# A change to a kernel

A Trainium2 kernel in Tile. Each change is traced through the code before it is run; then its result is given, and at the end why.

## The inputs

From the reference program:

~~~python
D_MODEL = 1024
BATCH = 1
SEQ = 256
DEPTH = 1
MEM_LEN = 256
CHUNK = 64
ML_HEADS = 4
ML_DV = D_MODEL // ML_HEADS
ML_DQK = ML_DV // 2
ML_QK_W = ML_HEADS * ML_DQK
ML_V_W = ML_HEADS * ML_DV
GDN_DK = 128
GDN_DV = 128
GDN_QK_HEADS = D_MODEL // GDN_DK
GDN_V_HEADS = 2 * GDN_QK_HEADS
GDN_QK_W = GDN_QK_HEADS * GDN_DK
GDN_V_W = GDN_V_HEADS * GDN_DV
GDN_CONV_CH = 2 * GDN_QK_W + GDN_V_W
CONV_K = 4
XA_HEADS = 4
XA_DH = D_MODEL // XA_HEADS
N_EXPERTS = 32
TOP_K = 4
D_EXPERT = D_MODEL
SWIGLU_LIMIT = 7.0
SWIGLU_ALPHA = 1.702
MOE_BLOCK = 256
DN_ALPHA = (2 * DEPTH) ** 0.25
DN_BETA = (8 * DEPTH) ** -0.25
LN_EPS = 1e-5
RMS_EPS = 1e-6
IN_SPLITS = (ML_QK_W, ML_QK_W, ML_V_W, ML_V_W, 2 * ML_HEADS,
             GDN_CONV_CH, GDN_V_W, GDN_V_HEADS, GDN_V_HEADS, D_MODEL, D_MODEL)
IN_W = sum(IN_SPLITS)
kernel_name = 'hybrid_mlstm_gdn_xattn_moe_deepnorm'
~~~

The reference program's inputs, by name, type and shape:

~~~text
x: float32 [1, 256, 1024]
mem: float32 [1, 256, 1024]
ln_in_g: float32 [1024]
ln_in_b: float32 [1024]
w_in: float32 [1, 1024, 11304]
ml_gate_bias: float32 [1, 8]
ml_norm_g: float32 [1, 1024]
gdn_conv_w: float32 [1, 4, 4096]
gdn_a_log: float32 [1, 16]
gdn_dt_bias: float32 [1, 16]
gdn_norm_g: float32 [1, 128]
w_branch_ml: float32 [1, 1024, 1024]
w_branch_gdn: float32 [1, 2048, 1024]
w_mix_out: float32 [1, 1024, 1024]
ln1_g: float32 [1, 1024]
ln1_b: float32 [1, 1024]
xa_wq: float32 [1, 1024, 1024]
xa_wk: float32 [1, 1024, 1024]
xa_wv: float32 [1, 1024, 1024]
xa_wo: float32 [1, 1024, 1024]
ln2_g: float32 [1, 1024]
ln2_b: float32 [1, 1024]
w_router: float32 [1, 1024, 32]
b_router: float32 [1, 32]
w_gu: float32 [1, 32, 1024, 2048]
b_gu: float32 [1, 32, 2048]
w_dn: float32 [1, 32, 1024, 1024]
b_dn: float32 [1, 32, 1024]
ln3_g: float32 [1, 1024]
ln3_b: float32 [1, 1024]
~~~

## The kernel

This version passes the check below. Parts that the changes do not touch are left out, as marked.

~~~python
from contextlib import ExitStack
import concourse.bass as bass
import concourse.tile as tile
from concourse import mybir
from concourse._compat import with_exitstack
F32 = mybir.dt.float32
F32R = mybir.dt.float32r
BF16 = mybir.dt.bfloat16
I32 = mybir.dt.int32
U32 = mybir.dt.uint32
AF = mybir.ActivationFunctionType
OP = mybir.AluOpType
AX = mybir.AxisListType
PSUM = bass.MemoryType.PSUM
DRAM = bass.MemoryType.DRAM
S = 256
D = 1024
KT = 8
CH = 64
NCH = S // CH
HQ = 8
HV = 16
MH = 4
NE = 32
CAP = 64
ALPHA = 2.0 ** 0.25
NEG = -1.0e30
RING = 20
ORD = "vmvvmvvmvvmvmmmm"
JY = 2
FILL = ["", "", "0", "gu", ""]
IY = 4
KD = (1, 1)
KQ = ((0, 1), (1, 1), (2, 1), (0, 0), (3, 1), (1, 0), (2, 0), (3, 0))
DS = 6
LN1Y = 2
GM_PRE = 3
R0 = 2
LY = 2
LY0 = 2
LY1 = 1
RY = [1, 0, 1, 2, 1, 1]
LK = 2
# ... lines 44 to 46 left out
    def __init__(self, w2d, r0, c0, x, tm=False, first=True, last=True, evac=None, before=None, after=None):
        self.w2d, self.r0, self.c0, self.x, self.tm = w2d, r0, c0, x, tm
        self.first, self.last, self.evac, self.before, self.after = first, last, evac, before, after
        self.ps, self.half_evac = None, None
@with_exitstack
def tile_layer(ctx: ExitStack, tc: tile.TileContext, A, out, stop=None):
# ... lines 53 to 57 left out
    const = ctx.enter_context(tc.tile_pool(name="const", bufs=1))
    keep = ctx.enter_context(tc.tile_pool(name="keep", bufs=1))
    dram = ctx.enter_context(tc.tile_pool(name="dram", bufs=1, space=DRAM))
    pctx = ctx.enter_context(ExitStack())
    psum = pctx.enter_context(tc.tile_pool(name="psum", bufs=1, space=PSUM))
    sm = ctx.enter_context(tc.tile_pool(name="small", bufs=2))
    rctx = ctx.enter_context(ExitStack())
    wpool = rctx.enter_context(tc.tile_pool(name="wpool", bufs=1, side="right"))
    act1 = rctx.enter_context(tc.tile_pool(name="act1", bufs=6, side="right"))
    tmp = rctx.enter_context(tc.tile_pool(name="tmp", bufs=9, side="right"))
    lctx = ctx.enter_context(ExitStack())
    act2 = lctx.enter_context(tc.tile_pool(name="act2", bufs=9))
    mk_pool = lctx.enter_context(tc.tile_pool(name="mix_small", bufs=1))
    def ps_proj(name):
        return psum.tile([128, 512], F32, name=name, tag="pp", bufs=3)
    def ps_misc(name):
        return psum.tile([128, 512], F32, name=name, tag="pt", bufs=5)
    def a1(shape, dt, name):
        return act1.tile(shape, dt, name=name, tag="a1")
    def a2(shape, dt, name):
        return act2.tile(shape, dt, name=name, tag="a2")
    def t2(shape, name, dt=F32):
        return tmp.tile(shape, dt, name=name, tag="t2")
    def bcast_row(dst, ap1d):
        nc.gpsimd.dma_start(dst, bass.AP(tensor=ap1d.tensor, offset=ap1d.offset, ap=[[0, 128], [1, D]]))
    def dump(t):
        nc.sync.dma_start(out[0].rearrange("(t p) d -> p t d", p=128), t)
    blocks = []
    sides = []
    def load(b, by_cols=False):
        b.raw = wpool.tile([128, KT, 256], F32, name="w_raw", tag="w_raw", bufs=2)
        b.hi, b.lo = [], []
        for c in range(2 if by_cols else 0):
            cs = slice(c * 128, (c + 1) * 128)
            nc.sync.dma_start(b.raw[:, :, cs],
                              b.w2d[b.r0:b.r0 + D, b.c0 + c * 128:b.c0 + (c + 1) * 128].rearrange("(k p) c -> p k c", p=128))
        for kh in range(0 if by_cols else 2):
            r0 = b.r0 + kh * 512
            nc.sync.dma_start(b.raw[:, 4 * kh:4 * kh + 4],
                              b.w2d[r0:r0 + 512, b.c0:b.c0 + 256].rearrange("(k p) c -> p k c", p=128))
    def split_part(b, c):
        if b.tm:
            shape, raw = [128, 4, 256], b.raw[:, 4 * c:4 * c + 4]
        else:
            shape, raw = [128, KT, 128], b.raw[:, :, c * 128:(c + 1) * 128]
        sp = wpool.tile([128, 2] + shape[1:], F32R, name="w_sp", tag="w_sp", bufs=4)
        hi, lo = sp[:, 0], sp[:, 1]
        nc.scalar.copy(hi, raw)
        nc.vector.tensor_sub(lo, raw, hi)
        b.hi.append(hi)
        b.lo.append(lo)
    def half(b, c, ks=None):
        xh, xl = b.x
        if b.ps is None:
            if b.last and not b.half_evac:
                b.ps = ps_proj("ps_proj").rearrange("p (c t) -> p c t", c=2)
            else:
# ... lines 115 to 117 left out
        for k in ks or range(KT):
            st, sp = b.first and k == 0, b.last and k == KT - 1
            if b.tm:
                wh, wl = b.hi[k // 4][:, k % 4], b.lo[k // 4][:, k % 4]
# ... lines 122 to 129 left out
    def step_sides():
        for g in list(sides):
            try:
                next(g)
            except StopIteration:
                sides.remove(g)
    def drain(g):
        if g in sides:
            for _ in g:
                pass
            sides.remove(g)
    def spawn(g):
        sides.append(g)
        try:
            next(g)
        except StopIteration:
            sides.remove(g)
        return g
    def run_blocks(seq, ahead=()):
        full = list(seq) + list(ahead)
        def get(i):
            return full[i] if i < len(full) else None
        prev = None
        for i, b in enumerate(seq):
            for c in range(2):
                if c == 0:
                    for j in (i, i + 1, i + 2):
                        nb = get(j)
                        if nb is not None and not hasattr(nb, "raw"):
                            load(nb)
                    while len(b.hi) < 2:
                        split_part(b, len(b.hi))
                nb = get(i + 1)
                while nb is not None and len(nb.hi) < (2 if nb.tm else c + 1):
                    split_part(nb, len(nb.hi))
                if c == 0 and b.before:
                    b.before()
                if not b.first and c == 0:
                    b.ps = full[i - 1].ps if i else prev_ps
                half(b, c)
                step_sides()
                if c == 0 and prev is not None and prev.last and prev.evac:
                    spawn(prev.evac(prev.ps))
                    prev = None
                if b.half_evac:
                    b.half_evac(b.ps[c], c)
            prev = b
        if prev is not None and prev.evac:
            spawn(prev.evac(prev.ps))
    def evac_now(gen):
        for _ in gen:
            pass
    ident = const.tile([128, 128], F32, name="ident")
    imj = const.tile([128, 128], F32, name="imj")
    nc.gpsimd.iota(imj, pattern=[[1, 128]], base=0, channel_multiplier=-1, allow_small_or_imprecise_dtypes=True)
    nc.vector.tensor_scalar(ident, imj, 0.0, None, op0=OP.is_equal)
    ones = const.tile([128, 128], F32, name="ones")
    nc.vector.memset(ones, 1.0)
    eps_ln = const.tile([128, 1], F32, name="eps_ln")
    nc.vector.memset(eps_ln, 1e-5)
    eps_rms = const.tile([128, 1], F32, name="eps_rms")
    nc.vector.memset(eps_rms, 1e-6)
    mt = a1([128, 2, D], F32, "mem_t")
    for c in range(2):
        for t in range(2):
            nc.sync.dma_start(mt[:, t, c * 512:(c + 1) * 512], mem2[t * 128:(t + 1) * 128, c * 512:(c + 1) * 512])
    hres = keep.tile([128, 2, D], F32, name="hres")
    def affine_col(dst, src, g, b, on_act):
        if on_act:
            nc.scalar.activation(dst, src, AF.Identity, bias=b, scale=g)
        else:
            nc.vector.tensor_scalar(dst, src, g, b, op0=OP.mult, op1=OP.add)
    def transpose_split(src, hi, lo, gb=None):
        for kp in range(KT // 2):
# ... lines 204 to 208 left out
            h = ps
            if gb is not None:
                h = t2([128, 2, S], "hT")
                for k in range(2):
# ... lines 213 to 217 left out
    def gen_affine(gb, g, b, n):
        bcast_row(gb[:, 0], g)
        bcast_row(gb[:, 1], b)
        for _ in range(n):
            yield
        for t in range(2):
            yield
            nc.vector.tensor_mul(hres[:, t], hres[:, t], gb[:, 0])
            yield
            nc.vector.tensor_add(hres[:, t], hres[:, t], gb[:, 1])
    def small_params():
        P = {}
# ... lines 230 to 232 left out
        rb = P["rb"] = mk_pool.tile([128, 2], F32, name="rb")
        nc.gpsimd.memset(rb, 0.0)
        def col(dst, ap, off, n, step):
            nc.gpsimd.dma_start(dst, bass.AP(tensor=ap.tensor, offset=ap.offset + off, ap=[[step, n], [1, 1]]))
# ... lines 237 to 241 left out
        P["smif"] = mk_pool.tile([128, KT, 8], F32, name="smif")
        P["sgab"] = mk_pool.tile([128, KT, 32], F32, name="sgab")
# ... lines 244 to 251 left out
    P = small_params()
# ... lines 253 to 256 left out
    mask128 = mk_pool.tile([128, 128], F32, name="mask128")
    nc.vector.tensor_scalar(mask128, imj, 0.0, NEG, op0=OP.is_lt, op1=OP.mult)
    mask_t = mk_pool.tile([128, CH], F32, name="mask_t")
    mask_n = mk_pool.tile([128, CH], F32, name="mask_n")
# ... lines 261 to 264 left out
    sel_m = mk_pool.tile([MH, MH, 128], F32, name="sel_m")
    nc.vector.tensor_copy(sel_m, ident[:MH, :MH][:, :, None].to_broadcast([MH, MH, 128]))
    sel_p = a2([16, HQ, 2, 64], F32, "sel_p")
    r16 = mk_pool.tile([16, 2, HQ], F32, name="r16")
    nc.vector.tensor_copy(r16, ident[:16, :16].rearrange("r (p h) -> r p h", p=2))
    nc.vector.tensor_copy(sel_p, r16.rearrange("r p h -> r h p")[:, :, :, None].to_broadcast([16, HQ, 2, 64]))
    rst = mk_pool.tile([96, 2, 3, HQ], F32, name="rst")
# ... lines 272 to 274 left out
    sgn = mk_pool.tile([128, 1], F32, name="sgn")
# ... lines 276 to 288 left out
    kT_d = dram.tile([128, KT * S], F32, name="kT_d")
    C = {}
    def gen_ln_in():
        st = sm.tile([128, 2, 2, 6], F32, name="ln_st0")
        mv = sm.tile([128, 2, 4], F32, name="ln_mv0")
        for _ in range(LY0):
            yield
        for t in range(2):
            for i in range(2):
                nc.vector.bn_stats(st[:, t, i], hres[:, t, i * 512:(i + 1) * 512])
            nc.vector.bn_aggr(mv[:, t, 0:2], st[:, t])
        nc.scalar.activation(mv[:, :, 2], mv[:, :, 1], AF.Sqrt, bias=eps_ln)
        nc.vector.reciprocal(mv[:, :, 3], mv[:, :, 2])
        for _ in range(LY1):
            yield
        for t in range(2):
            nc.vector.tensor_scalar(hres[:, t], hres[:, t], mv[:, t, 0:1], mv[:, t, 3:4], op0=OP.subtract, op1=OP.mult)
        pg = ps_misc("ps_gbin")
        nc.tensor.transpose(pg[:, :16], P["gb_r"], ident[:16, :16])
        gbc = mk_pool.tile([128, 16], F32, name="gbc_in")
        nc.vector.tensor_copy(gbc, pg[:, :16])
        for _ in range(LY):
            yield
        for i, _ in enumerate(transpose_split(hres, hT_hi, hT_lo, gbc)):
            if i % LK == LK - 1:
                yield
    def ev_xk(u):
        def f(ps):
            nc.scalar.copy(kT_sp[:, 2 * u:2 * u + 2], ps)
            if u == 3:
                nc.gpsimd.dma_start(kT_d, kT_sp.rearrange("p k t -> p (k t)"))
            return
            yield
        return f
    def gen_rows0():
        fac = C["fac"] = mk_pool.tile([128, 1], F32, name="fac")
# ... lines 325 to 331 left out
        cw = C["cw"] = mk_pool.tile([128, 4, 32], F32, name="cw")
        nc.vector.tensor_copy(cw, pv[:, 0:128].rearrange("p (j t) -> p j t", j=4))
        ng = C["ng"] = mk_pool.tile([128, 9], F32, name="ng")
# ... lines 335 to 337 left out
    def gen_rows():
# ... lines 339 to 344 left out
        stack = C["stack"] = mk_pool.tile([96, S], F32, name="stack")
        nc.vector.memset(stack, 0.0)
        L = slice(64, 112)
        R = a2([128, 8, S], F32, "row_tmp")
        rows, sp_u, sp_w, sp_l, cum, dmul = (R[:, i] for i in range(6))
        li = R[0:MH, 6]
        bcum = R[0:MH, 7]
        nc.vector.tensor_scalar(rows[L], ps[L, :S], rb[L, 0:1], sgn[L], op0=OP.add, op1=OP.mult)
        nc.vector.tensor_scalar(li, ps[0:4, :S], rb[0:4, 0:1], None, op0=OP.add)
        nc.scalar.activation(sp_w[L], rows[L], AF.Abs)
        nc.scalar.activation(sp_u[L], sp_w[L], AF.Exp, scale=-1.0)
        nc.vector.memset(dmul, 1.0)
        for c in range(NCH):
            nc.vector.memset(dmul[96:128, c * CH:c * CH + 1], 0.0)
        nc.vector.tensor_scalar(sp_w[L], sp_u[L], 1.0, None, op0=OP.add)
        for _ in range(RY[0]):
            yield
        nc.scalar.activation(sp_l[L], sp_w[L], AF.Ln)
        nc.vector.scalar_tensor_tensor(sp_u[L], sp_w[L], 1.0, sp_u[L], op0=OP.subtract, op1=OP.subtract)
        nc.vector.reciprocal(sp_w[L], sp_w[L])
        for _ in range(RY[1]):
# ... lines 366 to 372 left out
        for _ in range(RY[2]):
# ... lines 374 to 378 left out
        for _ in range(RY[3]):
# ... lines 380 to 386 left out
        gcol = C["gcol"] = mk_pool.tile([128, NCH, 3, HQ], F32, name="gcol")
        nc.vector.tensor_copy(gcol, pg)
        edec = C["edec"] = mk_pool.tile([128, NCH, HQ], F32, name="edec")
        nc.vector.tensor_sub(edec, gcol[:, :, 2], gcol[:, :, 0])
        nc.scalar.activation(edec, edec, AF.Exp)
        egam = C["egam"] = mk_pool.tile([128, NCH, HQ], F32, name="egam")
        nc.scalar.activation(egam, gcol[:, :, 0], AF.Exp)
        for _ in range(RY[4]):
# ... lines 395 to 398 left out
        mc = C["mc"] = mk_pool.tile([MH, S], F32, name="mc")
# ... lines 400 to 402 left out
        for _ in range(RY[5]):
# ... lines 404 to 413 left out
        egt = C["egt"] = mk_pool.tile([128, NCH, HV], F32, name="egt")
        nc.scalar.activation(egt, pe1, AF.Exp)
        mflo = C["mflo"] = mk_pool.tile([128, 2, MH], F32, name="mflo")
        nc.scalar.activation(mflo, pc[:, :, 1], AF.Exp, scale=-1.0)
        mcol = C["mcol"] = mk_pool.tile([128, 2, MH], F32, name="mcol")
# ... lines 419 to 443 left out
    ss = mk_pool.tile([128, NCH, 16], F32, name="ss")
    sel16 = mk_pool.tile([128, 31], F32, name="sel16")
    nc.gpsimd.memset(sel16, 0.0)
    nc.gpsimd.memset(sel16[:, 15:16], 1.0)
    b2 = mk_pool.tile([128, NCH, HQ], F32, name="b2")
    begam = mk_pool.tile([128, NCH, HQ], F32, name="begam")
    rbeta = mk_pool.tile([128, NCH, HQ], F32, name="rbeta")
    def conv_taps(ps, ch0):
        cw = C["cw"]
        y = t2([128, 2, S], "cv_y")
        for c in range(2):
            nc.scalar.activation(y[:, c], ps[:, c], AF.Copy, scale=cw[:, 3, ch0 + c:ch0 + c + 1])
        for j in range(1, 4):
            for c in range(2):
                nc.vector.scalar_tensor_tensor(y[:, c, j:], ps[:, c, :S - j], cw[:, 3 - j, ch0 + c:ch0 + c + 1],
                                               y[:, c, j:], op0=OP.mult, op1=OP.add)
        return y
# ... lines 461 to 508 left out
    def gen_kk():
        e_t, e_n, gcol = C["e_t"], C["e_n"], C["gcol"]
        yield
        t = sm.tile([128, NCH, HQ], F32, name="b2_t")
# ... lines 513 to 530 left out
    def gen_inv():
        a_n = C["e_n"]
        an2 = a_n.rearrange("p h c j -> p (h c) j")
        a_d = dram.tile([4, 32, 32, 32], F32, name="a_d")
# ... lines 535 to 544 left out
        for _ in range(4):
# ... lines 546 to 557 left out
        xt_d = dram.tile([4, 32, 32, 32], F32, name="xt_d")
        x_d = dram.tile([2, 32, 32, 32], F32, name="x_d")
# ... lines 560 to 570 left out
        for _ in range(IY):
# ... lines 572 to 610 left out
    oss = mk_pool.tile([128, NCH, HQ], F32, name="oss")
    def gen_scan():
# ... lines 613 to 616 left out
        for c in range(NCH):
            V = {}
            def key_state(g):
                gs = slice(4 * g, 4 * g + 4)
                p = ps_misc("ps_ks").rearrange("p (h d) -> p h d", h=4)
                for k in range(4):
                    for par in range(2):
                        nc.tensor.matmul(p[par * 64:par * 64 + 64, k], kq[g][:, k, c, 0], st[:, 4 * g + k, par],
                                         start=True, stop=True)
                t1 = t2([128, 4, 128], "sc_t")
                nc.vector.tensor_mul(t1, p, begam[:, c, gs][:, :, None].to_broadcast([128, 4, 128]))
                nc.vector.tensor_sub(vP[g][:, :, c], vP[g][:, :, c], t1)
# ... lines 629 to 688 left out
        t = sm.tile([128, NCH, HQ], F32, name="os_t")
# ... lines 690 to 704 left out
    M = {}
    def ev_mqk(u):
        def f(ps):
            if "qk" not in M:
                M["qk"] = a1([128, 2, MH, S], F32, "mqk")
            nc.scalar.activation(M["qk"][:, u // 2, 2 * (u % 2):2 * (u % 2) + 2], ps, AF.Copy,
                                 scale=1.0 if u < 2 else 128.0 ** -0.5)
            return
            yield
        return f
    def ev_mv(u):
        def f(ps):
            if "v" not in M:
                M["v"] = a1([128, 2, MH, 256], F32, "mvt")
            nc.scalar.copy(M["v"][:, :, u], ps)
            return
            yield
        return f
    def gen_mlstm():
        mqk, mvt, mc, mcol, mflo = M["qk"], M["v"], C["mc"], C["mcol"], C["mflo"]
        hm = M["h"] = a1([128, 2, D], F32, "hm")
        v4 = mk_pool.tile([128, 3, MH, 2], F32, name="ml_v")
        E = {}
# ... lines 728 to 774 left out
    def ev_gm(u):
        def f(ps):
            if "gm" not in M:
                M["gm"] = a1([128, KT, S], F32, "gm")
            nc.scalar.activation(M["gm"][:, 2 * u:2 * u + 2], ps, AF.Sigmoid)
            return
            yield
        return f
# ... lines 783 to 804 left out
    def ev_yml(u):
        def f(ps):
            m = M["gm"][:, 2 * u:2 * u + 2]
            nc.vector.tensor_mul(m, m, ps)
            return
            yield
        return f
    og = []
    def ev_gz(u):
        def f(ps):
            drain(C["scan"])
            if len(og) <= u // 4:
                og.append((a2([128, KT, S], F32R, f"og_hi{u // 4}"), a2([128, KT, S], F32R, f"og_lo{u // 4}")))
            sg = t2([128, 2, S], "gate_s")
            nc.scalar.activation(sg, ps, AF.Silu)
            hi, lo = og[u // 4]
            ks = slice(2 * (u % 4), 2 * (u % 4) + 2)
            nc.vector.tensor_mul(sg, sg, C["oT"][u // 4][:, ks])
            yield
            nc.scalar.copy(hi[:, ks], sg)
            nc.vector.tensor_sub(lo[:, ks], sg, hi[:, ks])
        return f
    mT = []
    def ev_gg(u):
        def f(ps):
            if "gg" not in M:
                M["gg"] = a1([128, 4, 2, S], F32, "gg")
            nc.scalar.activation(M["gg"][:, u], ps, AF.Sigmoid)
            return
            yield
        return f
    def ev_yg(u):
        def f(ps):
            if not mT:
                mT.extend([a1([128, KT, S], F32R, "mT_hi"), a1([128, KT, S], F32R, "mT_lo")])
            sg = M["gg"][:, u]
            ks = slice(2 * u, 2 * u + 2)
            for c in range(2):
                nc.vector.tensor_mul(sg[:, c], sg[:, c], ps[c])
            nc.vector.tensor_add(sg, sg, M["gm"][:, ks])
            nc.scalar.copy(mT[0][:, ks], sg)
            nc.vector.tensor_sub(mT[1][:, ks], sg, mT[0][:, ks])
            return
            yield
        return f
    LN = {}
    def ev_res(which, u):
        def f(ps, t=slice(0, 2)):
            if which not in LN:
                LN[which] = (sm.tile([128, 2, 4, 6], F32, name=f"ln_st{which}"), sm.tile([128, 2, 4], F32, name=f"ln_mv{which}"))
            cs = slice(u * 256, (u + 1) * 256)
            nc.vector.scalar_tensor_tensor(hres[:, t, cs], hres[:, t, cs], ALPHA, ps, op0=OP.mult, op1=OP.add)
            for i in (range(2) if isinstance(t, slice) else [t]):
                nc.vector.bn_stats(LN[which][0][:, i, u], hres[:, i, cs])
            return
            yield
        return f
    def ev_norm(which):
        def f(ps, t):
            for _ in ev_res(which, 3)(ps, t):
                pass
            st, mv = LN[which]
            nc.vector.bn_aggr(mv[:, t, 0:2], st[:, t])
            nc.scalar.activation(mv[:, t, 2:3], mv[:, t, 1:2], AF.Sqrt, bias=eps_ln)
            nc.vector.reciprocal(mv[:, t, 3:4], mv[:, t, 2:3])
            nc.vector.tensor_scalar(hres[:, t], hres[:, t], mv[:, t, 0:1], mv[:, t, 3:4], op0=OP.subtract, op1=OP.mult)
        return f
# ... lines 872 to 897 left out
    for i, _ in enumerate(transpose_split(mt, memT_hi, memT_lo)):
# ... lines 899 to 906 left out
    def start_kk():
        def g():
            yield from gen_kk()
            yield from gen_inv()
            while C.get("v_done", 0) < HQ:
                yield
            yield from gen_scan()
        C["scan"] = spawn(g())
    conv[10].before = start_kk
    def start_decay():
        spawn(gen_decay())
# ... lines 918 to 943 left out
    XA = {}
    def gen_mem2():
        mt2 = a1([128, 2, D], F32, "mem_t2")
        nc.gpsimd.dma_start(mt2, mem2.rearrange("(t p) d -> p t d", p=128))
        XA["m_hi"] = a1([128, KT, S], F32R, "memT2_hi")
        XA["m_lo"] = a1([128, KT, S], F32R, "memT2_lo")
        for _ in range(3):
            yield
        yield from transpose_split(mt2, XA["m_hi"], XA["m_lo"])
# ... lines 953 to 963 left out
    late = ctx.enter_context(tc.tile_pool(name="late", bufs=1, reuse_waits="tile"))
    ring1 = ctx.enter_context(tc.tile_pool(name="ring1", bufs=6, reuse_waits="tile"))
    xctx = ctx.enter_context(ExitStack())
    xa2 = xctx.enter_context(tc.tile_pool(name="xa2", bufs=3, reuse_waits="tile"))
    def ax(shape, dt, name):
        return xa2.tile(shape, dt, name=name, tag="ax")
    W = {"n": 0, "pool2": None, "t": {}}
    def load_expert_tile():
        n = W["n"]
        if n >= NE * 12:
            return
        W["n"] += 1
        e, i = divmod(n, 12)
        r = n if n < RING - 1 else (list(range(8)) + [RING - 1] + list(range(8, RING - 1)))[(n - RING + 1) % RING]
        if r < 6:
            w = ring1.tile([128, 2 * D], F32, name="ew1", tag="ew1")
        elif r < 12:
            w = a1([128, 2 * D], F32, "ew2")
        elif r < 14:
            w = wpool.tile([128, 2 * D], F32, name="ew3", tag="w_raw", bufs=2)
        elif r < 18:
            w = wpool.tile([128, 2 * D], F32, name="ew4", tag="w_sp", bufs=4)
        else:
            w = W["pool2"].tile([128, 2 * D], F32, name="ew5", tag="ew5")
        if i < 8:
            nc.sync.dma_start(w, A["w_gu"][0, e, i * 128:(i + 1) * 128, :])
        else:
            k = i - 8
            for q in range(2) if n == NE * 12 - 1 else [slice(0, 2)]:
                nc.sync.dma_start(w.rearrange("p (k c) -> p k c", k=2)[:, q],
                                  A["w_dn"][0, e, k * 256:(k + 1) * 256, :].rearrange("(k p) c -> p k c", p=128)[:, q])
        W["t"][e, i] = w
    gbr = late.tile([32, 128], F32, name="gbr")
    for i, nm in enumerate(("ln1_g", "ln1_b", "ln2_g", "ln2_b")):
        nc.gpsimd.dma_start(gbr[8 * i:8 * i + 8], A[nm].rearrange("o (k p) -> (o k) p", p=128))
    gbc = late.tile([128, 32], F32, name="gbc")
    wr = late.tile([128, KT, NE], F32, name="wr")
    nc.gpsimd.dma_start(wr, A["w_router"][0].rearrange("(k p) e -> p k e", p=128))
    br = late.tile([1, NE], F32, name="br")
    nc.gpsimd.dma_start(br, A["b_router"])
    bgu = late.tile([128, 512], F32, name="bgu")
    for g in range(4):
        nc.gpsimd.dma_start(bgu[g * 32:(g + 1) * 32], A["b_gu"][0, :, g * 512:(g + 1) * 512])
    bdn = late.tile([128, 512], F32, name="bdn")
# ... lines 1008 to 1010 left out
    io32 = late.tile([128, NE], F32, name="io32")
    nc.gpsimd.iota(io32, pattern=[[1, NE]], base=0, channel_multiplier=0, allow_small_or_imprecise_dtypes=True)
    io64 = late.tile([128, CAP], F32, name="io64")
    nc.gpsimd.iota(io64, pattern=[[1, CAP]], base=1, channel_multiplier=0, allow_small_or_imprecise_dtypes=True)
    tri = late.tile([128, 128], BF16, name="tri")
    nc.vector.tensor_scalar(tri, imj, 0.0, None, op0=OP.is_gt)
    ones_b = late.tile([128, 128], BF16, name="ones_b")
    nc.vector.memset(ones_b, 1.0)
    def affine2(dst, src, k, on_act):
        affine_col(dst, src, gbc[:, 16 + k:17 + k], gbc[:, 24 + k:25 + k], on_act)
    def gen_ln1():
        pg2 = ps_misc("ps_g2")
        nc.tensor.transpose(pg2[:, :32], gbr, ident[:32, :32])
        nc.vector.tensor_copy(gbc, pg2[:, :32])
        hi = XA["h_hi"] = a1([128, KT, S], F32R, "h1T_hi")
        lo = XA["h_lo"] = a1([128, KT, S], F32R, "h1T_lo")
        for _ in range(LN1Y):
            yield
        yield from transpose_split(hres, hi, lo, gbc)
        kT = XA["kT"] = a1([128, KT, S], F32, "kT")
        nc.gpsimd.dma_start(kT.rearrange("p k t -> p (k t)"), kT_d)
        yield from gen_affine(ax([128, 2, D], F32, "ln1_gb"), A["ln1_g"], A["ln1_b"], 6)
    RT = {}
    def gen_router():
        wrg = RT["w"] = late.tile([128, KT, NE], F32, name="wrg")
# ... lines 1036 to 1040 left out
        rb = RT["b"] = late.tile([1, NE], F32, name="rbias")
# ... lines 1042 to 1048 left out
    def ev_xv(u):
        def f(ps):
            if "v" not in XA:
                XA["v"] = a1([128, 2, D], F32, "xv")
            nc.scalar.copy(XA["v"][:, :, u * 256:(u + 1) * 256], ps)
            return
            yield
        return f
    def attention(hd, q):
        kT = XA["kT"]
        if "o" not in XA:
            XA["o"] = (ax([128, KT, S], F32R, "xoT_hi"), ax([128, KT, S], F32R, "xoT_lo"))
        pss = ps_misc("ps_xs").rearrange("p (t m) -> p t m", t=2)
        pb = t2([128, 2, S], "x_p")
        v4 = sm.tile([128, 2, 4], F32, name="x_v")
# ... lines 1064 to 1068 left out
        for t in range(2):
            nc.scalar.activation(pb[:, t], pss[:, t], AF.Exp, bias=v4[:, t, 0:1], accum_out=v4[:, t, 1:2])
        nc.vector.reciprocal(v4[:, :, 2], v4[:, :, 1])
        for t in range(2):
            nc.vector.tensor_scalar(pb[:, t], pb[:, t], v4[:, t, 2:3], None, op0=OP.mult)
# ... lines 1074 to 1089 left out
    def ev_xq(u):
        def f(ps):
            q = t2([128, 2, S], "x_q")
            nc.scalar.activation(q, ps, AF.Copy, scale=1.0 / 16.0)
            yield
            yield from attention(u, q)
        return f
# ... lines 1097 to 1099 left out
    def fetch(to):
        def f():
            if W["n"] < to:
                load_expert_tile()
        return f
    def fetch_all(to):
        def f():
            while W["n"] < to:
                load_expert_tile()
        return f
    for b in xv_b + xq_b:
        b.before = fetch(6)
# ... lines 1112 to 1114 left out
    run_blocks(xv_b[:3], att[:2])
    while "kT" not in XA:
        next(g_ln1)
    for b in xq_b:
# ... lines 1119 to 1122 left out
    for b in wo_b[:2]:
        b.ps = [(ps_proj if b is wo_b[0] else ps_misc)("ps_proj%d" % c)[:, :256] for c in range(2)]
    load(wo_b[2])
    fetch_all(10)()
# ... lines 1127 to 1160 left out
    moe = ctx.enter_context(tc.tile_pool(name="moe", bufs=1, reuse_waits="tile"))
    W["pool2"] = ctx.enter_context(tc.tile_pool(name="ring4", bufs=2, reuse_waits="tile"))
    zT = W["pool2"].tile([128, KT, S], F32, name="zT", tag="ew5")
    fetch_all(RING - 1)()
    def m2(shape, name, dt=F32):
        return tmp.tile(shape, dt, name=name, tag="t2")
    z = hres
    def to_zT(t, ps2):
        for kq in range(2):
            ps = ps2[kq].rearrange("p (k t) -> p k t", k=4)
            for k in range(4):
                kk = 4 * kq + k
                nc.tensor.transpose(ps[:, k], z[:, t, kk * 128:(kk + 1) * 128], ident)
            (nc.vector.tensor_copy if t and kq else nc.scalar.copy)(zT[:, 4 * kq:4 * kq + 4, t * 128:(t + 1) * 128], ps)
    def logits(t, ps):
        nc.tensor.matmul(ps[:, :NE], ones[0:1, :], RT["b"], start=True, stop=False)
        for k in range(KT):
            nc.tensor.matmul(ps[:, :NE], zT[:, k, t * 128:(t + 1) * 128], RT["w"][:, k], start=False, stop=k == KT - 1)
        return ps[:, :NE]
# ... lines 1180 to 1182 left out
    psum = ctx.enter_context(tc.tile_pool(name="psum2", bufs=1, space=PSUM, reuse_waits="tile"))
    pacc = [[psum.tile([128, 512], F32, name=f"pacc{t}{n}") for n in range(2)] for t in range(2)]
    def ps_x(name):
        return psum.tile([128, 512], F32, name=name, tag="px", bufs=2)
    def ps_gu(name):
        return psum.tile([128, 512], F32, name=name, tag="pgu", bufs=2)
    top = moe.tile([128, 2, 8], F32, name="top")
    tix = moe.tile([128, 2, 8], U32, name="tix")
    oh4 = moe.tile([128, 2, 4, NE], F32, name="oh4")
    rtb = moe.tile([128, 2, NE], BF16, name="rtb")
    def residual(t, n):
        for k in range(4):
            nc.tensor.matmul(pacc[t][n][:, k * 128:(k + 1) * 128], zT[:, 4 * n + k, t * 128:(t + 1) * 128],
                             RT["dg"][n][:, k], start=k == 0, stop=False, skip_group_check=True)
    def gu_bias(e, i):
        w = ps_gu("ps_u" if i else "ps_g")
        for n in range(2):
            g = 2 * i + n
            nc.tensor.matmul(w[n * 64:n * 64 + 64],
                             ident[g * 32:(g + 1) * 32, g * 32 + e:g * 32 + e + 1].to_broadcast([NE, CAP]),
                             bgu[g * 32:(g + 1) * 32], start=True, stop=False,
                             tile_position=(g * 32, n * 64))
        return w
    gu0 = []
    def fill(i):
        for c in FILL[i]:
            if c in "gu":
                gu0.append(gu_bias(0, "gu".index(c)))
            else:
                residual(*divmod(int(c), 2))
# ... lines 1213 to 1217 left out
    for t in range(2):
        nc.vector.max(top[:, t], lg[t])
        nc.vector.max_index(tix[:, t], top[:, t], lg[t])
        nc.vector.tensor_tensor(oh4[:, t], io32[:, None, :].to_broadcast([128, 4, NE]),
                                tix[:, t, 0:4][:, :, None].to_broadcast([128, 4, NE]), op=OP.is_equal)
        with nc.allow_low_precision("counts of 0 and 1"):
            nc.vector.tensor_reduce(rtb[:, t], oh4[:, t].rearrange("p k e -> p e k"), axis=AX.X, op=OP.add)
    fill(2)
    pp = ps_x("ps_pos")[:, :3 * NE].rearrange("p (t e) -> p t e", t=3)
# ... lines 1227 to 1231 left out
    pos = moe.tile([128, 2, NE], F32, name="pos")
    nc.vector.scalar_tensor_tensor(pos, pp[:, 0:2], 1.0, rtb, op0=OP.add, op1=OP.mult)
    EB = 2
    XG = {}
    def gather(b, part=slice(0, EB)):
        if b not in XG:
            XG[b] = (moe.tile([128, 2, EB, CAP], F32, name="oh"), moe.tile([128, KT, EB, CAP], F32, name="xg"))
# ... lines 1239 to 1253 left out
    cnt = moe.tile([128, NE], F32, name="cnt")
# ... lines 1255 to 1258 left out
    w4 = moe.tile([128, 2, 4], F32, name="w4")
    wsum = moe.tile([128, 2, 2], F32, name="wsum")
    nc.vector.tensor_tensor(w4, top[:, :, 0:4], top[:, :, 0:1].to_broadcast([128, 2, 4]), op=OP.subtract)
    nc.scalar.activation(w4, w4, AF.Exp)
    nc.vector.tensor_reduce(wsum[:, :, 0], w4, axis=AX.X, op=OP.add)
    nc.vector.reciprocal(wsum[:, :, 1], wsum[:, :, 0])
    nc.vector.tensor_mul(w4, w4, wsum[:, :, 1:2].to_broadcast([128, 2, 4]))
    for t in range(2):
        nc.vector.tensor_mul(oh4[:, t], oh4[:, t], w4[:, t][:, :, None].to_broadcast([128, 4, NE]))
    gate = moe.tile([128, 2, NE], F32, name="gate")
    nc.vector.tensor_reduce(gate, oh4.rearrange("p t k e -> p t e k"), axis=AX.X, op=OP.add)
    ov = moe.tile([128, NE], F32, name="ov")
    nc.vector.tensor_scalar(ov, cnt, float(CAP), None, op0=OP.is_gt)
    zr32 = moe.tile([128, NE], F32, name="zr32")
    nc.vector.memset(zr32, 0.0)
    rank = moe.tile([128, NE], F32, name="rank")
    nc.vector.tensor_tensor_scan(rank, zr32, ov, 0.0, op0=OP.add, op1=OP.add)
    nov = moe.tile([1, 1], I32, name="nov")
    nc.vector.tensor_copy(nov, rank[0:1, NE - 1:NE])
    gov = moe.tile([128, 2, NE], F32, name="gov")
    nc.vector.scalar_tensor_tensor(gov, pos, float(CAP), gate, op0=OP.is_gt, op1=OP.mult)
    def gates_transposed():
        pgt = ps_x("ps_gT")
        gT = m2([128, S], "gT")
        g2 = m2([128, 2, 2, 64], "g2")
        nc.vector.memset(g2, ALPHA)
        nc.vector.tensor_copy(g2[:, :, :, 0:NE], gate[:, :, None, :].to_broadcast([128, 2, 2, NE]))
        for t in range(2):
            nc.tensor.transpose(pgt[:, t * 128:(t + 1) * 128], g2[:, t].rearrange("p a e -> p (a e)"), ident)
        nc.vector.tensor_copy(gT, pgt[:, :S])
        return gT
    def swiglu(pg, pu):
        g = m2([128, 512], "sw_g")
        nc.vector.tensor_scalar(g, pg, 7.0, None, op0=OP.min)
        sg = m2([128, 512], "sw_s")
        nc.scalar.activation(sg, g, AF.Sigmoid, scale=1.702)
        u = m2([128, 512], "sw_u")
        nc.vector.tensor_scalar(u, pu, 7.0, -7.0, op0=OP.min, op1=OP.max)
        nc.vector.scalar_tensor_tensor(g, u, 1.0, g, op0=OP.add, op1=OP.mult)
        nc.vector.tensor_mul(g, g, sg)
        return g
    def combine(e, ct, y):
        for t in range(2):
            for n in range(2):
                q = slice(n * 64, n * 64 + 64)
                nc.tensor.matmul(pacc[t][n], ct[q, t * 128:(t + 1) * 128], y[q], start=False, stop=e == NE - 1,
                                 skip_group_check=True)
    st3 = moe.tile([128, 2, 2, 6], F32, name="ln_st3")
    mv3 = moe.tile([128, 2, 2], F32, name="ln_mv3")
    sd3 = moe.tile([128, 4], F32, name="ln_sd3")
    def ln3_stats():
        for t in range(2):
            for n in range(2):
                nc.vector.bn_stats(st3[:, t, n], pacc[t][n])
            nc.vector.bn_aggr(mv3[:, t], st3[:, t])
        nc.scalar.activation(sd3[:, 0:2], mv3[:, :, 1], AF.Sqrt, bias=eps_ln)
        nc.vector.reciprocal(sd3[:, 0:2], sd3[:, 0:2])
        nc.vector.scalar_tensor_tensor(sd3[:, 2:4], mv3[:, :, 0], -1.0, sd3[:, 0:2], op0=OP.mult, op1=OP.mult)
    def overflow(ovt, brow, ovw):
        hT, aT = ovt[:, 0], ovt[:, 1]
        cur = moe.tile([128, 1], F32, name="cur")
        nc.vector.memset(cur, 1.0)
        sel = moe.tile([128, NE], F32, name="ov_sel")
        gc = moe.tile([128, 4], F32, name="ov_gc")
        scr = moe.tile([128, NE], F32, name="ov_scr")
        eid = moe.tile([1, 1], I32, name="ov_eid")
        n_ov = nc.values_load(nov[0:1, 0:1], min_val=0, max_val=NE)
        with tc.For_i(0, n_ov, 1):
            nc.vector.scalar_tensor_tensor(sel, rank, cur, ov, op0=OP.is_equal, op1=OP.mult)
            nc.vector.tensor_scalar(cur, cur, 1.0, None, op0=OP.add)
            for t in range(2):
                nc.vector.scalar_tensor_tensor(scr, gov[:, t], 1.0, sel, op0=OP.mult, op1=OP.mult,
                                               accum_out=gc[:, t:t + 1])
            nc.vector.scalar_tensor_tensor(scr, io32, 1.0, sel, op0=OP.mult, op1=OP.mult, accum_out=gc[:, 2:3])
            nc.vector.tensor_copy(eid, gc[0:1, 2:3])
            ev = nc.sync.value_load(eid[0:1, 0:1], min_val=0, max_val=NE - 1)
            nc.sync.dma_start(brow, A["b_gu"][0, bass.ds(ev, 1)])
            nw = 0
            for t in range(2):
                for k in range(0, KT, 4):
                    ps = ps_x("ov_hT")
                    for i in range(4):
                        nc.tensor.transpose(ps[:, i * 128:(i + 1) * 128], z[:, t, (k + i) * 128:(k + i + 1) * 128], ident)
                    for i in range(4):
                        affine2(hT[:, k + i], ps[:, i * 128:(i + 1) * 128], k + i, bool(i % 2))
                for j in range(2):
                    pgu = [ps_gu("ov_g"), ps_gu("ov_u")]
                    for i in range(2):
                        c0 = i * D + j * 512
                        nc.tensor.matmul(pgu[i], ones[0:1, :], brow[:, c0:c0 + 512], start=True, stop=False)
                    for k in range(KT):
                        w = ovw[nw % 2].rearrange("p (i c) -> p i c", i=2)[:, :, :512]
                        nw += 1
                        src = A["w_gu"][0, bass.ds(ev, 1), k * 128:(k + 1) * 128, :]
                        src = src.rearrange("o p (i c) -> p (o i) c", i=2)[:, :, j * 512:(j + 1) * 512]
                        nc.sync.dma_start(w, src)
                        for i in range(2):
                            nc.tensor.matmul(pgu[i], hT[:, k], w[:, i], start=False, stop=k == KT - 1)
                    a = swiglu(pgu[0], pgu[1])
                    pa = ps_x("ov_pa")
                    for b in range(4):
                        nc.tensor.transpose(pa[:, b * 128:(b + 1) * 128], a[:, b * 128:(b + 1) * 128], ident)
                    nc.scalar.copy(aT[:, 4 * j:4 * j + 4].rearrange("p b s -> p (b s)"), pa)
                py = [ps_gu("ov_y0"), ps_gu("ov_y1")]
                for k in range(KT):
                    w = ovw[nw % 2][:, :D]
                    nw += 1
                    nc.sync.dma_start(w, A["w_dn"][0, bass.ds(ev, 1), k * 128:(k + 1) * 128, :].rearrange("o p c -> (o p) c"))
                    for n in range(2):
                        nc.tensor.matmul(py[n], aT[:, k], w[:, n * 512:(n + 1) * 512], start=k == 0, stop=k == KT - 1)
                for n in range(2):
                    ysb = m2([128, 512], "ov_ys")
                    nc.scalar.activation(ysb, py[n], AF.Copy, scale=gc[:, t:t + 1])
                    nc.vector.tensor_add(pacc[t][n], pacc[t][n], ysb)
            ln3_stats()
    pend = None
    def expert(e):
        nonlocal pend
        oh, xg = XG[e // EB]
        ei = e % EB
        wt = W["t"]
        og = m2([128, 2, 2, CAP], "ohg")
        for t in range(2):
            nc.vector.tensor_scalar(og[:, t], oh[:, t, ei:ei + 1].to_broadcast([128, 2, CAP]),
                                    gate[:, t, e:e + 1], None, op0=OP.mult)
        pg, pu = [gu_bias(e, i) for i in range(2)] if e else gu0
        for k in range(KT):
            for w, c0 in ((pg, 0), (pu, D)):
                for n in range(2):
                    nc.tensor.matmul(w[n * 64:n * 64 + 64], xg[:, k, ei], wt[e, k][:, c0 + n * 512:c0 + (n + 1) * 512],
                                     start=False, stop=k == KT - 1)
            if e == 0 and k == 4:
                gT = gates_transposed()
            if e == NE - 1 and k == 2:
                combine(*pend)
                pend = None
        a = swiglu(pg, pu)
        if pend:
            combine(*pend)
        elif e == 0:
            for t in range(2):
                for n in range(2):
                    if str(2 * t + n) not in "".join(FILL):
                        residual(t, n)
                    q = slice(n * 64, n * 64 + 33)
                    nc.tensor.matmul(pacc[t][n], gT[q, t * 128:(t + 1) * 128], bdn[q], start=False, stop=False,
                                     skip_group_check=True)
        if e == 0:
            gather(0, slice(1, EB))
        elif ei == EB - 1 and e + 1 < NE:
            gather(e // EB + 1)
        pa = ps_x("ps_aT")
        for b in range(4):
            nc.tensor.transpose(pa[:, b * 128:(b + 1) * 128], a[:, b * 128:(b + 1) * 128], ident)
        aT = m2([128, 4, 2, CAP], "aT")
        nc.scalar.copy(aT.rearrange("p b n s -> p (b n s)"), pa)
        pc = ps_x("ps_ct")
        for t in range(2):
            nc.tensor.transpose(pc[:, t * 128:(t + 1) * 128], og[:, t].rearrange("p a s -> p (a s)"), ident)
        ct = m2([128, S], "ct")
        nc.vector.tensor_copy(ct, pc[:, :S])
        py = ps_x("ps_y")
        for k in range(KT):
            wd = wt[e, 8 + k // 2].rearrange("p (k c) -> p k c", k=2)[:, k % 2]
            for n in range(2):
                nc.tensor.matmul(py[n * 64:n * 64 + 64], aT[:, k % 4, k // 4], wd[:, n * 512:(n + 1) * 512],
                                 start=k == 0, stop=k == KT - 1)
        y = m2([128, 512], "y")
        nc.scalar.copy(y, py)
        pend = (e, ct, y)
    for e in range(NE):
        while W["n"] < min(NE * 12, 12 * (e + 1) + RING - (e == 0)):
            load_expert_tile()
        if e == NE - 1:
            gb3 = ring1.tile([128, 2, D], F32, name="ln3_gb", tag="ew1")
            for i, nm in enumerate(("ln3_g", "ln3_b")):
                row = A[nm]
                nc.sync.dma_start(gb3[:, i], bass.AP(tensor=row.tensor, offset=row.offset, ap=[[0, 128], [1, D]]))
            yo = a1([128, 2, D], F32, "yo")
            ovt = a1([128, 2, KT, 128], F32, "ov_t")
            brow = a1([128, 2 * D], F32, "ov_b")[0:1]
            ovw = [a1([128, 2 * D], F32, "ov_w") for _ in range(2)]
        expert(e)
    combine(*pend)
    ln3_stats()
    overflow(ovt, brow, ovw)
    for t in range(2):
        for n in range(2):
            ns = slice(n * 512, (n + 1) * 512)
            nc.scalar.activation(yo[:, t, ns], pacc[t][n], AF.Identity, bias=sd3[:, 2 + t:3 + t], scale=sd3[:, t:t + 1])
            nc.vector.tensor_mul(yo[:, t, ns], yo[:, t, ns], gb3[:, 0, ns])
            (nc.gpsimd if t != n else nc.vector).tensor_add(yo[:, t, ns], yo[:, t, ns], gb3[:, 1, ns])
            nc.sync.dma_start(out[0, t * 128:(t + 1) * 128, ns], yo[:, t, ns])
_INS = ['x', 'mem', 'ln_in_g', 'ln_in_b', 'w_in', 'ml_gate_bias', 'ml_norm_g', 'gdn_conv_w', 'gdn_a_log',
        'gdn_dt_bias', 'gdn_norm_g', 'w_branch_ml', 'w_branch_gdn', 'w_mix_out', 'ln1_g', 'ln1_b',
        'xa_wq', 'xa_wk', 'xa_wv', 'xa_wo', 'ln2_g', 'ln2_b', 'w_router', 'b_router', 'w_gu', 'b_gu',
        'w_dn', 'b_dn', 'ln3_g', 'ln3_b']
def kernel(**inputs):
# ... lines 1457 to 1463 left out
    for name in _INS:
        a = _np.ascontiguousarray(inputs[name])
        arrays[f"in_{name}_dram"] = a
        aps[name] = nc.dram_tensor(f"in_{name}_dram", a.shape, _mybir.dt.from_np(a.dtype), kind="ExternalInput").ap()
    out = nc.dram_tensor("out_0_dram", (1, S, D), _mybir.dt.from_np(_np.dtype("float32")), kind="ExternalOutput").ap()
# ... lines 1469 to 1473 left out
~~~

## The check

Each version is built for the chip and then run in the instruction-level simulator with its race detector on. The run must end, and the outputs must be finite and agree with the reference within bounds. A version can fail by a data race, a semaphore race, a deadlock, NaN or inf, wrong values, a read of memory that it has not written, or a refusal by the build. The simulator fills memory that was never written with NaN and refuses most reads of bytes that still belong to an earlier tile. Tile gives a tile its slot at its first write; tiles of one tag take their slots in the order in which the code first writes them, while other ready work may be reordered; a deadlock over slots is found when the kernel is built. The race detector takes semaphore waits and drains, with what follows from them, as order. Queue order serves between TensorE's matmuls and transposes, except in the row-tile case below; on another engine it does not order a compute instruction's write after an earlier compute instruction's read, whatever the distance. It also counts as data races, when nothing orders them, two engines on one PSUM bank and 32-partition quadrant, reads included; two matmuls from different row tiles of one tiling mode into one bank and quadrant; and two Pool instructions in which different Q7 cores both read or both write the same 16 partitions, the cores being counted from each operand's start partition. A wait on an engine's compute instruction covers its earlier compute instructions. Most reads of SBUF or PSUM bytes last written under another tensor's name are refused, padding included.

## Change 1, to the kernel above

~~~diff
--- before.py
+++ after.py
@@ -28,6 +28,8 @@
 RING = 20
 ORD = "vmvvmvvmvvmvmmmm"
 JY = 2
+CK = 2
+CT = (0,)
 FILL = ["", "", "0", "gu", ""]
 IY = 4
 KD = (1, 1)
@@ -1297,32 +1299,21 @@
         nc.vector.scalar_tensor_tensor(g, u, 1.0, g, op0=OP.add, op1=OP.mult)
         nc.vector.tensor_mul(g, g, sg)
         return g
-    def combine(e, ct, y):
-        for t in range(2):
+    def combine(e, ct, y, ts=range(2)):
+        for t in ts:
             for n in range(2):
                 q = slice(n * 64, n * 64 + 64)
                 nc.tensor.matmul(pacc[t][n], ct[q, t * 128:(t + 1) * 128], y[q], start=False, stop=e == NE - 1,
                                  skip_group_check=True)
     st3 = moe.tile([128, 2, 2, 6], F32, name="ln_st3")
     mv3 = moe.tile([128, 2, 2], F32, name="ln_mv3")
-    sd3 = moe.tile([128, 4], F32, name="ln_sd3")
-    def ln3_stats():
-        for t in range(2):
-            for n in range(2):
-                nc.vector.bn_stats(st3[:, t, n], pacc[t][n])
-            nc.vector.bn_aggr(mv3[:, t], st3[:, t])
-        nc.scalar.activation(sd3[:, 0:2], mv3[:, :, 1], AF.Sqrt, bias=eps_ln)
-        nc.vector.reciprocal(sd3[:, 0:2], sd3[:, 0:2])
-        nc.vector.scalar_tensor_tensor(sd3[:, 2:4], mv3[:, :, 0], -1.0, sd3[:, 0:2], op0=OP.mult, op1=OP.mult)
-    def overflow(ovt, brow, ovw):
+    sd3 = moe.tile([128, 2], F32, name="ln_sd3")
+    def overflow(n_ov, cur, ovt, brow, ovw):
         hT, aT = ovt[:, 0], ovt[:, 1]
-        cur = moe.tile([128, 1], F32, name="cur")
-        nc.vector.memset(cur, 1.0)
         sel = moe.tile([128, NE], F32, name="ov_sel")
         gc = moe.tile([128, 4], F32, name="ov_gc")
         scr = moe.tile([128, NE], F32, name="ov_scr")
         eid = moe.tile([1, 1], I32, name="ov_eid")
-        n_ov = nc.values_load(nov[0:1, 0:1], min_val=0, max_val=NE)
         with tc.For_i(0, n_ov, 1):
             nc.vector.scalar_tensor_tensor(sel, rank, cur, ov, op0=OP.is_equal, op1=OP.mult)
             nc.vector.tensor_scalar(cur, cur, 1.0, None, op0=OP.add)
@@ -1370,7 +1361,6 @@
                     ysb = m2([128, 512], "ov_ys")
                     nc.scalar.activation(ysb, py[n], AF.Copy, scale=gc[:, t:t + 1])
                     nc.vector.tensor_add(pacc[t][n], pacc[t][n], ysb)
-            ln3_stats()
     pend = None
     def expert(e):
         nonlocal pend
@@ -1389,12 +1379,11 @@
                                      start=False, stop=k == KT - 1)
             if e == 0 and k == 4:
                 gT = gates_transposed()
-            if e == NE - 1 and k == 2:
-                combine(*pend)
-                pend = None
+            if e == NE - 1 and k == CK:
+                combine(*pend, CT)
         a = swiglu(pg, pu)
         if pend:
-            combine(*pend)
+            combine(*pend, range(2) if e < NE - 1 else [t for t in range(2) if t not in CT])
         elif e == 0:
             for t in range(2):
                 for n in range(2):
@@ -1430,25 +1419,42 @@
         while W["n"] < min(NE * 12, 12 * (e + 1) + RING - (e == 0)):
             load_expert_tile()
         if e == NE - 1:
+            cur = moe.tile([128, 1], F32, name="cur")
+            nc.vector.memset(cur, 1.0)
+            yo = a1([128, 2, D], F32, "yo")
+            ovt = a1([128, 2, KT, 128], F32, "ov_t")
+            brow = a1([128, 2 * D], F32, "ov_b")[0:1]
+            ovw = [a1([128, 2 * D], F32, "ov_w") for _ in range(2)]
+            overflow(n_ov, cur, ovt, brow, ovw)
             gb3 = ring1.tile([128, 2, D], F32, name="ln3_gb", tag="ew1")
             for i, nm in enumerate(("ln3_g", "ln3_b")):
                 row = A[nm]
                 nc.sync.dma_start(gb3[:, i], bass.AP(tensor=row.tensor, offset=row.offset, ap=[[0, 128], [1, D]]))
-            yo = a1([128, 2, D], F32, "yo")
-            ovt = a1([128, 2, KT, 128], F32, "ov_t")
-            brow = a1([128, 2 * D], F32, "ov_b")[0:1]
-            ovw = [a1([128, 2 * D], F32, "ov_w") for _ in range(2)]
         expert(e)
+        if e == 0:
+            n_ov = nc.values_load(nov[0:1, 0:1], min_val=0, max_val=NE)
     combine(*pend)
-    ln3_stats()
-    overflow(ovt, brow, ovw)
+    for t in range(2):
+        for n in range(2):
+            nc.vector.bn_stats(st3[:, t, n], pacc[t][n])
+        nc.vector.bn_aggr(mv3[:, t], st3[:, t])
+        nc.scalar.activation(sd3[:, t:t + 1], mv3[:, t, 1:2], AF.Sqrt, bias=eps_ln)
+        nc.vector.reciprocal(sd3[:, t:t + 1], sd3[:, t:t + 1])
+    nb3 = moe.tile([128, 1], F32, name="ln_nb3")
+    nc.vector.scalar_tensor_tensor(nb3, mv3[:, 1, 0:1], -1.0, sd3[:, 1:2], op0=OP.mult, op1=OP.mult)
     for t in range(2):
         for n in range(2):
             ns = slice(n * 512, (n + 1) * 512)
-            nc.scalar.activation(yo[:, t, ns], pacc[t][n], AF.Identity, bias=sd3[:, 2 + t:3 + t], scale=sd3[:, t:t + 1])
-            nc.vector.tensor_mul(yo[:, t, ns], yo[:, t, ns], gb3[:, 0, ns])
-            (nc.gpsimd if t != n else nc.vector).tensor_add(yo[:, t, ns], yo[:, t, ns], gb3[:, 1, ns])
-            nc.sync.dma_start(out[0, t * 128:(t + 1) * 128, ns], yo[:, t, ns])
+            v = yo[:, t, ns]
+            if t and n == 0:
+                nc.scalar.activation(v, pacc[t][n], AF.Identity, bias=nb3, scale=sd3[:, t:t + 1])
+                nc.gpsimd.tensor_mul(v, v, gb3[:, 0, ns])
+                nc.gpsimd.tensor_add(v, v, gb3[:, 1, ns])
+            else:
+                nc.vector.scalar_tensor_tensor(v, pacc[t][n], mv3[:, t, 0:1], gb3[:, 0, ns],
+                                               op0=OP.subtract, op1=OP.mult)
+                nc.vector.scalar_tensor_tensor(v, v, sd3[:, t:t + 1], gb3[:, 1, ns], op0=OP.mult, op1=OP.add)
+            nc.sync.dma_start(out[0, t * 128:(t + 1) * 128, ns], v)
 _INS = ['x', 'mem', 'ln_in_g', 'ln_in_b', 'w_in', 'ml_gate_bias', 'ml_norm_g', 'gdn_conv_w', 'gdn_a_log',
         'gdn_dt_bias', 'gdn_norm_g', 'w_branch_ml', 'w_branch_gdn', 'w_mix_out', 'ln1_g', 'ln1_b',
         'xa_wq', 'xa_wk', 'xa_wv', 'xa_wo', 'ln2_g', 'ln2_b', 'w_router', 'b_router', 'w_gu', 'b_gu',
~~~

### Trace

1. The diff, hunk by hunk.
 - Constants: `CK = 2` and `CT = (0,)` are added.
 - `combine` takes `ts`, which selects the `pacc[t]` banks it writes.
 - `sd3` shrinks from [128, 4] to [128, 2], and `ln3_stats` goes. `overflow` takes `n_ov` and `cur`, and the stats call inside its loop goes.
 - `expert`: at e = 31, k = 2 only t = 0 of the pending combine is issued. `pend` is kept, and t = 1 follows `swiglu`.
 - Driver: `overflow` runs before `expert(31)`, with `cur`, `yo`, `ovt`, `brow`, `ovw` declared ahead of it. `gb3` (ring1) is declared and loaded after it. `n_ov` is loaded after `expert(0)`.
 - Tail: stats per t, a new `nb3`, one ACT+Pool quarter and three VectorE quarters.

2. Names. `n_ov` is bound at the end of trip e = 0 and used in trip e = 31, so Python finds it. Its source `nov` is written by `nc.vector.tensor_copy(nov, rank[0:1, NE - 1:NE])` before the expert loop, and no later printed line writes it. `cur` is memset before the call, and the loop body reads it first in `scalar_tensor_tensor(sel, rank, cur, ov, ...)`. `rank`, `ov` and `gov` are set before expert 0. This closes at once.

3. Can the `a1` slots for `ovt`, `brow` and two `ovw` be held by weights of expert 31, which are now read after the loop? That would be a cycle. For n ≥ 19, r is the entry at (n-19) mod 20 of [0..7, 19, 8..18].
 - Expert 31 has n = 372..383, so n-19 = 353..364 and the indices are 13..19, 0..4. They give r = 12..18 and 0..4. None lies in 6..11, the `a1` range.
 - The last `a1` weights have indices 6, 7, 9..12, which are n = 365, 366, 368..371, all of expert 30. Their readers are the matmuls of `expert(30)`, emitted before `overflow`.
 - Four of six slots are needed in the loop. `yo` is named first but written last, and a slot comes at the first write, so it holds nothing during the loop.
 The r = 12..18 list for expert 31 closes the suspicion.

4. Can the loads of expert 31 wait on something behind the loop? At e = 30 the bound is min(384, 372 + 20) = 384, so every load is emitted by then. The slot of n = 383 (r = 4) was held by n = 363, a tile of expert 30; that of n = 372 (r = 12) by n = 352, expert 29. Both are read before the loop. `gb3` takes a ring1 slot while n = 379..383 hold five of the six. The sixth held n = 364 (index 5, r = 5), expert 30. It is free, and no cycle forms.

5. Other slots live across the loop.
 - `pend` is (30, ct, y): two of nine `t2` slots. The body's `swiglu` holds three and `ysb` one or two, so seven free slots suffice.
 - `px` has two buffers. The `pa`, `pc` and `py` of expert 30 are evacuated by `nc.scalar.copy(y, py)` and the copies before it.
 - `pgu` has two. `pg` and `pu` of expert 30 end at `swiglu`, and those of 31 are first written after the loop.
 - `gather(15)` is issued in expert 29, so `oh` and `xg` are complete; the loop writes neither.
 PSUM stays at 4 + 2 + 2 = 8 banks.

6. Is the accumulation broken by VectorE writing in the middle of the group? The loop does `nc.vector.tensor_add(pacc[t][n], pacc[t][n], ysb)`. Afterwards `combine(30)` and `combine(31)` add with `start=False`. By the Trainium skill's page on PSUM, VectorE writes leave the written-bits alone, and a matmul without the first flag adds where the bit is set.
 The bits come from `residual`: k = 0..3 covers columns 0..511 of each bank, with `start=k == 0` only. Later matmuls into that bank carry `start=False`, and the other groups' clears stay in their own banks. So all 512 columns are set, and the matmuls add onto the sum that VectorE left.
 The read comes before any `stop=True` on that bank. The same page states that a synchronised read of a partial sum within a group is allowed. Tile orders the reads by its dependency tracking: combine(29) was emitted in expert 30, before the loop.

7. Trips of the combines.
 - e = 0: `pend` is None, so the `elif e == 0` branch runs.
 - e = 1: `combine(0, ct, y, range(2))`.
 - e = 30: `range(2)` for expert 29.
 - e = 31: at k = 2, `combine(*pend, CT)` writes pacc[0][0..1]; after `swiglu`, the list is [1], so pacc[1][0..1]. `pend` becomes (31, ct, y), and the final call does both t with `stop=True`.
 Every expert is added once per t. `pend` stays truthy between the two parts, so neither is lost. The t = 0 matmuls sit among the open `pg`/`pu` groups, which occupy other banks. `ct` row slices 0..63 and 64..127 go to n = 0 and n = 1, distinct banks, so the two row tiles never share one.

8. Overflow values when moved. The body reads `z`, `gbc`, `gov`, `b_gu` rows through `brow`, and weights from DRAM. `z` is `hres`, which no expert line writes. Adding the overflow terms before combine(30) and combine(31) only changes the order of an fp32 sum. With zero trips the body is skipped, and none of its tiles is read outside it. The stats removed from the loop are taken once after the last combine, when `pacc` is complete. `ln3_stats` carried no explicit wait.

9. Tail arithmetic. `sd3[:, t]` = 1/sqrt(var + eps). In three quarters, v = (pacc - mean)·g and then v·sd + b. In t = 1, n = 0, ACT gives pacc·sd + nb3 with nb3 = -mean₁·sd₁, then Pool multiplies by g and adds b. Both equal the layer norm. `nb3` reads `mv3[:, 1, 0:1]` and `sd3[:, 1:2]`, written in the loop just before.

10. Tail legality and races.
 - `scalar_tensor_tensor(v, pacc[t][n], mv3[:, t, 0:1], gb3[:, 0, ns], ...)` has one PSUM tensor and one SBUF tensor; the scalar is a pointer. The PSUM page allows one PSUM tensor input. The second one has two SBUF inputs, both starting at partition 0.
 - Pool touches only `v` and `gb3`, in SBUF. Both Pool instructions start at partition 0, so the cores keep their own partitions.
 - ACT reads pacc[1][0]. VectorE's only tail read of that bank is `bn_stats`, which precedes `sd3[:, 1]`, the ACT scale. The other quarters are other banks, so ACT and VectorE do not meet in one.
 - `v` is written before each in-place read, and the output DMA depends on its last writer through Tile.
 Closed by these operands.

11. Space: `sd3` loses two columns and `nb3` adds one tile of 4 bytes per partition. Growth is at most one padding unit, so no sum is formed.

12. Registers: the `n_ov` value lives from e = 0 to e = 31 with no other printed register load between; `ev` is loaded only inside the loop. How For_i treats DMAs in flight on entry is Tile's work, since it generates all the semaphores.

13. Weighing: no certain fault was found. The riskiest new access is the VectorE read and write of `pacc` before the last combines, closed by the `residual` matmuls that set all columns and by `start=False` after them. Next is slot reuse in `a1`, closed by r = 12..18, 0..4 for expert 31. What remains is builder behaviour around a loop placed mid-stream. The forecast is a pass.

Verdict before the run: it passes the check (chance of passing: 83 in 100).

### Result

The version deadlocked.

~~~text
DeadlockException: Deadlock detected!
Tile sw_g_10645 (needed by I-10571, BassTileLoopBlock from kernel.py::1317) is waiting for a slot of tag 't2' of pool 'tmp' (bufs=9); only 2 of that tag's slots are held (by ct_10539, y_10558), but this control-flow block can't start until as many are free as its body uses.
If the tiles on a line above must be live at the same time, raise bufs= for their tag or give some of them another tag.
  line 1475, in kernel: with _tile.TileContext(nc) as tc:
~~~

## Trying a fix

The message says that the loop block, whose `sw_g` needs a `t2` slot, cannot start with two of nine held by `ct` and `y`. Both are expert 30's `pend`, read by `combine` in expert 31. `overflow(n_ov, cur, ovt, brow, ovw)`, now called before `expert(e)`, precedes that last reader, so block and release wait on each other. The body writes 2·2·3 tiles in `swiglu` and 2·2 `ysb`, sixteen through nine slots; the seven free ones are too few, though step 5 counts them enough. A repair can keep this one pair out of `t2`. Combining first would undo the split; more buffers would cost space. Tag `a1` has six slots and the body uses four (`ovt`, `brow`, two `ovw`), so one shared `a1` tile fits.

~~~diff
--- before.py
+++ after.py
@@ -1405,5 +1405,6 @@
         for t in range(2):
             nc.tensor.transpose(pc[:, t * 128:(t + 1) * 128], og[:, t].rearrange("p a s -> p (a s)"), ident)
-        ct = m2([128, S], "ct")
+        cy = a1([128, S + 512], F32, "cy") if e == NE - 2 else None
+        ct = m2([128, S], "ct") if cy is None else cy[:, :S]
         nc.vector.tensor_copy(ct, pc[:, :S])
         py = ps_x("ps_y")
@@ -1413,5 +1414,5 @@
                 nc.tensor.matmul(py[n * 64:n * 64 + 64], aT[:, k % 4, k // 4], wd[:, n * 512:(n + 1) * 512],
                                  start=k == 0, stop=k == KT - 1)
-        y = m2([128, 512], "y")
+        y = m2([128, 512], "y") if cy is None else cy[:, S:]
         nc.scalar.copy(y, py)
         pend = (e, ct, y)
~~~

No `t2` tile then lives across the loop, so all nine slots can be free at its start. The `a1` count is one for `cy` plus four in the body, five of six; `yo` is first written later. Expert 31's weights use no `a1` slot, and n = 365, read in expert 30 before `ct` is written, frees one. Space does not grow. What remains is a fault that the build stopped short of, in the loop placed mid-stream or the new tail. Chance of passing: 80 in 100.

The patched version passed the check.

The pass confirms that holding `ct` and `y` in `t2` across the loop was the fault, and that `a1` has room for `cy`. It does not show whether the body needs eight or all nine `t2` slots, and the patched version was not run on a chip. The patch cures the fault for the check. It keeps the split combine and the early loop, and gives up one spare `a1` slot.

## Why change 1 failed

The rule that decides comes from the message: for tiles that its body first writes, as the `t2` tiles here, a control-flow block starts only when as many slots of their tag are free as its body uses. A slot whose last reader has to run after the block can therefore never be freed for it. Before the change, the final `combine(*pend)` stood ahead of `overflow(ovt, brow, ovw)`, so no `t2` tile outlived the block's start.

On a chip. The build stops while the instructions are being ordered, so no program exists and nothing reaches a chip.

The trace in hindsight. Step 5 went wrong: "The body's `swiglu` holds three and `ysb` one or two, so seven free slots suffice." It found the two held slots and then counted only tiles live at one moment. It did not ask what the block needs in order to start.

The printed code gives both sides of the count: the `t2` requests in the body of `overflow` against `bufs=9`, and the reads of expert 30's `ct` and `y` after the loop. How many the body counts as using is likely all nine; the runs show only that seven do not suffice and that the patched version, which holds none, passes.

Step 12 touched the loop's entry but passed on with "Tile's work", and step 13 left "builder behaviour around a loop placed mid-stream" open while forecasting a pass. The weight-slot arithmetic in steps 3 and 4 holds, and the patch rests on it for its `a1` slot, but it says nothing of `t2`.

To carry over. When a change adds or moves a control-flow block such as `tc.For_i` in a Tile kernel, or lets a tile live across one, list per tag the tiles written before it and read after it, and compare the slots left with all the slots the body cycles through, not with its live tiles at one moment.
